# A change to a kernel

A Trainium2 kernel in Tile. Each change is traced through the code before it is run; then its result is given, and at the end why.

## The inputs

From the reference program:

~~~python
D_MODEL = 2048
BATCH = 1
SEQ = 512
DEPTH = 1
CHUNK = 64
N_META = 16
D_RWKV = 1024
RWKV_HEAD = 64
N_RWKV_HEADS = D_RWKV // RWKV_HEAD
D_DECAY_LORA = 64
D_AAA_LORA = 64
D_CONV = 1024
CONV_GROUP = 64
CONV_WIDTH = 3
RMS_EPS = 1e-6
LNX_EPS = 64e-5
RW_COLS = 4 * D_RWKV + D_DECAY_LORA + D_AAA_LORA
CV_COLS = 4 * D_CONV
IN_COLS = RW_COLS + CV_COLS
D_MIX = D_RWKV + D_CONV
kernel_name = "hymba_rwkv7_shortconv_block"
_drawn_inputs = setup_inputs
def setup_inputs(seed: int = 0) -> dict:
    key = jax.random.key(seed)
    ks = jax.random.split(key, 20)
    f32 = jnp.float32
    x = jax.random.normal(ks[0], (BATCH, SEQ, D_MODEL), f32)
    meta_tokens = jax.random.normal(ks[1], (N_META, D_MODEL), f32)
    norm_in_g = 1.0 + 0.05 * jax.random.normal(ks[2], (DEPTH, D_MODEL), f32)
    w_in = jax.random.normal(ks[3], (DEPTH, D_MODEL, IN_COLS), f32) * D_MODEL ** -0.5
    mu_shift = jax.random.uniform(ks[4], (DEPTH, RW_COLS), f32)
    w0 = jax.random.uniform(ks[5], (DEPTH, D_RWKV), f32, minval=-6.0, maxval=1.0)
    w_lora_up = jax.random.normal(ks[6], (DEPTH, D_DECAY_LORA, D_RWKV), f32) * D_DECAY_LORA ** -0.5
    a0 = 0.1 * jax.random.normal(ks[7], (DEPTH, D_RWKV), f32)
    a_lora_up = jax.random.normal(ks[8], (DEPTH, D_AAA_LORA, D_RWKV), f32) * D_AAA_LORA ** -0.5
    k_k = 0.85 + 0.05 * jax.random.normal(ks[9], (DEPTH, D_RWKV), f32)
    k_a = 1.0 + 0.05 * jax.random.normal(ks[10], (DEPTH, D_RWKV), f32)
    r_k = 0.1 * jax.random.normal(ks[11], (DEPTH, N_RWKV_HEADS, RWKV_HEAD), f32)
    lnx_g = 1.0 + 0.05 * jax.random.normal(ks[12], (DEPTH, D_RWKV), f32)
    lnx_b = 0.01 * jax.random.normal(ks[13], (DEPTH, D_RWKV), f32)
    conv_w = jax.random.normal(ks[14], (DEPTH, CONV_WIDTH, D_CONV), f32) * CONV_WIDTH ** -0.5
    w_out = jax.random.normal(ks[15], (DEPTH, D_MIX, D_MODEL), f32) * D_MIX ** -0.5
    norm_f_g = 1.0 + 0.05 * jax.random.normal(ks[16], (D_MODEL,), f32)
    return {"x": x, "meta_tokens": meta_tokens, "norm_in_g": norm_in_g, "w_in": w_in,
            "mu_shift": mu_shift, "w0": w0, "w_lora_up": w_lora_up, "a0": a0,
            "a_lora_up": a_lora_up, "k_k": k_k, "k_a": k_a, "r_k": r_k,
            "lnx_g": lnx_g, "lnx_b": lnx_b, "conv_w": conv_w, "w_out": w_out,
            "norm_f_g": norm_f_g}
def setup_inputs(seed=0):
    import zlib
    import numpy as np
    out = dict(_drawn_inputs(seed))
    spreads = {}
    factors = {'w_lora_up': 3.754,
     'a0': 5.063,
     'k_k': 12.272,
     'k_a': 3.761,
     'lnx_g': 3.981,
     'lnx_b': 28.445}
    for name, (base, spread) in spreads.items():
        noise = np.random.default_rng([zlib.crc32(name.encode()), seed]).standard_normal(out[name].shape)
        drawn = base * np.exp(spread * noise) if base else spread * noise
        out[name] = __import__('jax').numpy.asarray(drawn.astype(out[name].dtype))
    for name, factor in factors.items():
        out[name] = (out[name] * factor).astype(out[name].dtype)
    return out
~~~

## The kernel

This version passes the check below. Parts that the changes do not touch are left out, as marked.

~~~python
from contextlib import ExitStack, nullcontext
import numpy as np
import concourse.bass as bass
import concourse.tile as tile
from concourse import mybir
from concourse._compat import with_exitstack
F32 = mybir.dt.float32
F32R = mybir.dt.float32r
I32 = mybir.dt.int32
AF = mybir.ActivationFunctionType
ALU = mybir.AluOpType
AX = mybir.AxisListType
PSUM = bass.MemoryType.PSUM
DRAM = bass.MemoryType.DRAM
P = 128
DM = 2048
KT = DM // P
SEQ = 512
META = 16
L = SEQ + META
CH = 64
NCH = SEQ // CH + 1
LP = NCH * CH
NPAIR = 8
ALPHA = -0.3032653298563167
RMS_EPS = 1e-6
LNX_EPS = 64e-5
C_ID, C_GM, C_BM, C_HS, C_ON = 0, 128, 384, 512, 514
C_N = 515
V_NG, V_MU, V_W0, V_A0, V_KK, V_KA, V_LG, V_LB, V_RK, V_CW = 0, 16, 49, 57, 65, 73, 81, 89, 97, 105
V_N = 129
BLK = CH * 16 + 16
OPW = 9 * CH
O_AR, O_KK, O_BR, O_X, O_V, O_B, O_K = 0, 128, 256, 320, 384, 448, 512
SCR = NCH * 8 * BLK + 64
FW = dict(
    evac=34, start=1062, lora=2200, gram=8000, gram_b=13500, gram2=5500, misc=2000, v=2000, vt=1000, solve=24500, solve_first=30000,
    tr=3200, lev=3000, cp=4200, out=1500, begin=19500, p=2900, u=2900, s=5200, last=3700, mix=2600,
)
AHEAD, WEIGHTS = 6000, 3000
SLOT, XROW, OUT_AT = 1152, 640, 112
# ... lines 42 to 64 left out
def hymba_kernel(ctx: ExitStack, tc: tile.TileContext, xt, xtok, front, w_in, w_out, pv, lup, cst, msk, gf, out):
    nc = tc.nc
    ctx.enter_context(tc.manual_schedule(engines={mybir.EngineType.PE}))
    cp = ctx.enter_context(tc.tile_pool(name="cp", bufs=1))
    dp = ctx.enter_context(tc.tile_pool(name="dp", bufs=2, space=DRAM))
    wp = ctx.enter_context(tc.tile_pool(name="wp", bufs=3))
    pvt = cp.tile([P, V_N], F32, name="pvt")
    mhalf = cp.tile([P, 8], F32, name="mhalf")
    nc.gpsimd.memset(mhalf, -0.5)
    opd = [dp.tile([NCH * P * OPW], F32, tag=f"opd{j}", name=f"opd{j}", bufs=1) for j in range(NPAIR)]
    rbd = [dp.tile([P, SEQ], F32, tag=f"rbd{j}", name=f"rbd{j}", bufs=1) for j in range(NPAIR)]
    gated = [dp.tile([P, SEQ], F32, tag=f"gated{j}", name=f"gated{j}", bufs=1) for j in range(NPAIR)]
    yd = dp.tile([2 * NPAIR * CH, SEQ], F32, tag="yd", name="yd", bufs=1)
    mixd = {j: dp.tile([P, SEQ], F32, tag=f"mixd{j}", name=f"mixd{j}", bufs=1) for j in range(NPAIR, KT)}
    def col(off, i=0):
        return pvt[:, off + i : off + i + 1]
    def rsqrt(y, v):
        nc.gpsimd.tensor_tensor(out=y, in0=v, in1=mhalf[:, 0 : v.shape[1]], op=ALU.pow)
# ... lines 83 to 94 left out
    N_IN = len(stream)
    def column(j):
        what = plan[j][0]
        return {"B": 0, "gc": 0, "v": 80, "g": 80, "h": 80}.get(what, 16)
# ... lines 99 to 101 left out
    def slot(name, at):
        t = wp.tile([P, SLOT], F32R, tag="w", name=name, bufs=6)
        return t[:, at : at + 512], t[:, at + 512 : at + 1024]
    def slot_of(q):
        if q >= 2 * N_IN:
            return slot(f"w{q}", OUT_AT)
        n = q // 2
        return slot(f"w{q}", column(n % 4 if n < 8 else n // 2))
    def split_w(q, rq, eng):
        hi, lo = slot_of(q)
        nc.scalar.copy(hi, rq)
        low[q] = eng.tensor_tensor(out=lo, in0=rq, in1=hi.bitcast(F32), op=ALU.subtract).ins
        quarters[q] = (hi, lo)
    def prefetch(upto):
        while state["next"] < min(upto, len(stream) if chain else N_IN):
            j = state["next"]
            raw = chain[j - N_IN] if j >= N_IN else wp.tile([P, 1024], F32, tag="raw", name=f"wr{j}", bufs=3)
            state["dma"] = nc.sync.dma_start(raw, stream[j]).ins
            with tc.high_priority(offset=WEIGHTS):
                for q in range(2):
                    split_w(2 * j + q, raw[:, q * 512 : (q + 1) * 512], nc.gpsimd if q and 10 < j < N_IN else nc.vector)
            state["next"] = j + 1
    keep = ctx.enter_context(tc.tile_pool(name="keep", bufs=1, side="right"))
    ph2 = ExitStack()
    cq = ph2.enter_context(tc.tile_pool(name="cq", bufs=1, side="right", reuse_waits="tile"))
    ph1 = ExitStack()
    xp = ph1.enter_context(tc.tile_pool(name="xp", bufs=1))
    xh = xp.tile([P, KT, XROW], F32R, name="xh")
    xl = xp.tile([P, KT, XROW], F32R, name="xl")
    rs = xp.tile([P, L], F32, name="rs")
    la = cq.tile([P, 2, L], F32R, name="la")
    ones = cq.tile([P, P + 2], F32R, name="ones")
    omm = cq.tile([P, 33], F32, name="omm")
    hv = cq.tile([P, 6, 8], F32, name="hv")
    hl = cp.tile([P, 2, 8], F32, name="hl")
    smask = cq.tile([P, NCH, CH], F32, name="smask")
    cs = cq.tile([P, C_N], F32, name="cs")
    ms = cq.tile([P, CH], I32, name="ms")
    ident = cs[:, C_ID : C_ID + P]
    gmask = cs[:, C_GM : C_GM + 256].rearrange("p (h c) -> p h c", h=2)
    pm = ph1.enter_context(tc.tile_pool(name="pm", bufs=4, space=PSUM))
    pz = ph1.enter_context(tc.tile_pool(name="pz", bufs=2, space=PSUM))
    pi = ph1.enter_context(tc.tile_pool(name="pi", bufs=1, space=PSUM))
    scr_x = [dp.tile([SCR], F32, tag=f"sx{b}", name=f"sx{b}", bufs=1) for b in range(2)]
    tp = ph1.enter_context(tc.tile_pool(name="tp", bufs=1))
    def tr(name, dt=F32):
        return cq.tile([P, LP], dt, tag="tr", name=name, bufs=5)
    def tm(name):
        return tp.tile([P, L], F32, tag="tm", name=name, bufs=3)
    warm = tp.tile([P, 1], F32, name="warm")
    nc.gpsimd.memset(warm, 0.0)
    cold = tp.tile([P, 512], F32, tag="tm", name="cold", bufs=3)
    nc.vector.memset(cold, 0.0)
    pwarm = pi.tile([P, 512], F32, tag="ser", name="pwarm")
    for _ in range(2):
        nc.tensor.matmul(pwarm, cold[:, 0:P], cold, start=True, stop=True)
    accd = cq.tile([P, L], F32, tag="k", name="accd")
    raw = {}
    def view(tag, n):
        dims = {
            "v": [P, LP], "vs": [P, NCH, CH], "ar": [P, NCH, 2, CH], "bk": [P, NCH, 3, CH], "g": [P, SEQ],
            "r0": [P, SEQ], "xT0": [P, NCH, CH], "xT1": [P, NCH, CH], "e1": [P, NCH, CH + 1], "bt": [P, 2, NCH - 1, CH],
        }.get(tag, [P, 2, NCH, P])
        t = cq.tile(dims, F32, tag=tag, name=f"in_{tag}")
        return bass.AP(tensor=t.tensor, offset=t.offset, ap=[list(t.ap[0]), [1, n]])
    def load_x(tag, a, n):
        t = view(tag, n * L)
        nc.sync.dma_start(t.rearrange("p (k l) -> p k l", k=n), xt[:, a : a + n, :])
        for k in range(n):
            raw[a + k] = t[:, k * L : (k + 1) * L]
    def split_x(kt, cols=slice(0, L)):
        gain = ng[:, kt : kt + 1]
        nc.scalar.activation(xh[:, kt, cols], raw[kt][:, cols], AF.Copy, scale=gain)
        return nc.vector.scalar_tensor_tensor(
            out=xl[:, kt, cols], in0=raw[kt][:, cols], scalar=gain, in1=xh[:, kt, cols].bitcast(F32),
            op0=ALU.mult, op1=ALU.subtract,
        ).ins
    def square_x(kt, first=False):
        sq = accd if first else tr(f"sqx{kt}")[:, 0:L]
        nc.scalar.activation(sq, raw[kt], AF.Square)
        if not first:
            nc.vector.tensor_tensor(out=accd, in0=accd, in1=sq, op=ALU.add)
    def load_w(n, tag):
        t = view(tag, 512)
        nc.sync.dma_start(t, stream[n][:, 512:1024])
        return t
    def split_piece(n, a, t):
        hi, lo = quarters[2 * n]
        cols = slice(a, a + t.shape[1])
        nc.scalar.copy(hi[:, cols], t)
        nc.vector.tensor_tensor(out=lo[:, cols], in0=t, in1=hi[:, cols].bitcast(F32), op=ALU.subtract)
    for n in range(4):
        quarters[2 * n] = slot_of(2 * n)
    F0, F1, F2 = KT + P + L, 4 * P + L, 8 * P + 2 * L
    fr = [view("bt", F0), view("r0", 3 * P), view("bk", F1), view("gt0", F2)]
    o = 0
    for t in fr:
        nc.sync.dma_start(t, front[:, o : o + t.shape[1]])
        o += t.shape[1]
    ng = fr[0]
    raw[0], raw[1] = fr[0][:, KT + P : F0], fr[2][:, 4 * P : F1]
    for k in range(2):
        raw[2 + k] = fr[3][:, 8 * P + k * L : 8 * P + (k + 1) * L]
    later_w = [load_w(0, "g")]
    load_x("gt1", 4, 4)
    later_w += [load_w(1, "xT1"), load_w(2, "e1"), load_w(3, "xT0")]
    nc.scalar.activation(warm, warm, AF.Tanh)
    load_x("ar", 8, 2)
    load_x("v", 10, 1)
    load_x("vs", 11, 1)
    nc.sync.dma_start(pvt, pv)
    with tc.manual_schedule(engines={mybir.EngineType.DVE, mybir.EngineType.Activation}):
        split_piece(0, 0, fr[0][:, KT : KT + P])
        split_x(0, slice(0, L // 2))
        split_x(0, slice(L // 2, L))
        for n in (1, 2, 3):
            split_piece(n, 0, fr[1][:, (n - 1) * P : n * P])
        split_x(1)
        for n in range(4):
            split_piece(n, P, fr[2][:, n * P : (n + 1) * P])
        for kt in (2, 3):
            split_x(kt)
            if kt == 2:
                for n in range(4):
                    split_piece(n, 2 * P, fr[3][:, 2 * n * P : 2 * (n + 1) * P])
        split_w(1, later_w[0], nc.vector)
        for kt in range(4, 8):
            split_x(kt)
        split_w(3, later_w[1], nc.vector)
        square_x(2, True)
        square_x(3)
        for n in (2, 3):
            split_w(2 * n + 1, later_w[n], nc.vector)
        square_x(0)
        square_x(1)
        head = split_x(8)
    with tc.issue_after(head):
        state["next"] = 4
        prefetch(6)
        for kt in range(9, 12):
            split_x(kt)
            square_x(kt - 5)
        load_x("gt0", 12, 4)
        for kt in range(12, KT):
            split_x(kt)
            square_x(kt - 5)
        for kt in range(KT - 5, KT):
            square_x(kt)
    nc.sync.dma_start(cs, cst)
    nc.sync.dma_start(ms, msk)
    zt = tm("zt")
    nc.gpsimd.memset(zt, 0.0)
    for b in range(2):
        for o, n in ((0, 293), (293, 292)):
            nc.sync.dma_start(scr_x[b][P * o : P * (o + n)].rearrange("(p f) -> p f", p=P), zt[:, 0:n])
    nc.gpsimd.memset(smask, 1.0)
    nc.gpsimd.memset(smask[:, :, 0:1], 0.0)
    with tc.issue_after(head):
        nc.vector.tensor_scalar(
            out=omm, in0=pvt[:, V_MU : V_MU + 33], scalar1=-1.0, scalar2=1.0, op0=ALU.mult, op1=ALU.add
        )
        for d, off in (
            (hv[:, 0], V_W0), (hv[:, 1], V_A0), (hv[:, 2], V_KK), (hv[:, 3], V_KA),
            (hv[:, 5], V_RK), (hl[:, 0], V_LG), (hl[:, 1], V_LB),
        ):
            nc.vector.tensor_scalar(
                out=d, in0=pvt[:, off : off + 8], scalar1=0.5, scalar2=None, op0=ALU.mult
            )
        nc.vector.tensor_scalar(
            out=hv[:, 4], in0=pvt[:, V_KA : V_KA + 8], scalar1=-0.5, scalar2=1.0, op0=ALU.mult, op1=ALU.add
        )
    nc.scalar.copy(ones, cs[:, C_BM : C_BM + P + 2])
    HALF = SEQ // 2
    FULL = ((0, HALF), (HALF, L))
    TAIL = ((0, HALF), (HALF, SEQ + 2))
    REAL = ((0, SEQ),)
    PLACED = ((0, SEQ, META), (SEQ, SEQ + 2, META - 2), (SEQ + 2, L, 0))
    def steps(ps, ranges, k4, q, ks=range(4), rs_=range(2)):
        hi, lo = quarters[q]
        for r, (a, b) in enumerate(ranges):
            if r not in rs_:
                continue
            for k in ks:
                kt = 4 * k4 + k
                w = slice(k * P, (k + 1) * P)
                for n, (ww, xx) in enumerate(((hi, xh), (hi, xl), (lo, xh))):
                    nc.tensor.matmul(
                        ps[r], ww[:, w], xx[:, kt, a:b], start=(kt == 0 and n == 0), stop=(kt == KT - 1 and n == 2)
                    )
                    yield (b - a) * 0.43
    def banks(ranges, name, pool, tag):
        return [pool.tile([P, b - a], F32, tag=tag, name=f"ps_{name}_{r}") for r, (a, b) in enumerate(ranges)]
    def main(j, ranges, name):
        prefetch(2 * j + 4)
        ps = banks(ranges, name, pm, "main")
        for k4 in range(4):
            if k4 == 1:
                prefetch(2 * j + 5)
            for r in (1, 0) if name[0] == "k" else range(len(ranges)):
                yield from steps(ps, ranges, k4, 4 * j + k4, rs_=(r,))
        return ps
    def scaled(ranges, ps, dst, base):
        for (a, b), p in zip(ranges, ps):
            for c, d, t in PLACED:
                c0, d0 = max(a, c), min(b, d)
                if c0 < d0:
                    o = t + c0 - c - base
                    nc.vector.tensor_tensor(
                        out=dst[:, o : o + d0 - c0], in0=p[:, c0 - a : d0 - a], in1=rs[:, c0:d0], op=ALU.mult
                    )
    def shift_full(ps, m, name, dst):
        pr = cq.tile([P, L + 1], F32, tag="pr", name=f"pr_{name}", bufs=2)
        nc.gpsimd.memset(pr[:, 0:1], 0.0)
        scaled(FULL, ps, pr, -1)
        sh = tm(f"sh_{name}")[:, 0:L]
        nc.scalar.activation(sh, pr[:, 0:L], AF.Copy, scale=col(V_MU, m))
        for (a, b), d in dst:
            nc.vector.scalar_tensor_tensor(
                out=d, in0=pr[:, a + 1 : b + 1], scalar=omm[:, m : m + 1], in1=sh[:, a:b], op0=ALU.mult, op1=ALU.add
            )
    def shift_real(ps, m, name, dst):
        pr = cq.tile([P, L + 1], F32, tag="pr", name=f"pr_{name}", bufs=2)
        scaled(TAIL, ps, pr, 14)
        sh = tm(f"sh_{name}")[:, 0:SEQ]
        nc.scalar.activation(sh, pr[:, 1 : SEQ + 1], AF.Copy, scale=col(V_MU, m))
        nc.vector.scalar_tensor_tensor(
            out=dst, in0=pr[:, 2 : SEQ + 2], scalar=omm[:, m : m + 1], in1=sh, op0=ALU.mult, op1=ALU.add
        )
    def padded(t):
        return (((0, META), t[:, 0:META]), ((META, L), t[:, CH:LP]))
    def gate(g, name):
        th = tm(f"th_{name}")[:, 0:SEQ]
        nc.scalar.activation(th, g, AF.Tanh, scale=0.5)
        nc.vector.scalar_tensor_tensor(out=g, in0=th, scalar=1.0, in1=g, op0=ALU.add, op1=ALU.mult)
    def use_lora(ps):
        pre = tm("lora_pre")[:, 0:L]
        shift_full(ps, 32, "lora", (((0, L), pre),))
        th = tr("lora_th")[0:64, 0:L]
        al = tr("lora_al")[0:64, 0:L]
        nc.scalar.activation(th, pre[0:64], AF.Tanh)
        nc.vector.tensor_copy(al, pre[64:128])
        for j, t in enumerate((th, al)):
            nc.scalar.copy(la[0:64, j], t)
            nc.vector.tensor_tensor(out=la[64:128, j], in0=t, in1=la[0:64, j].bitcast(F32), op=ALU.subtract)
    got = {}
    def behind_of(what):
        return tc.issue_after(state.pop(what)) if what in state else nullcontext()
    def use(what, i, ps):
        if what == "lora":
            use_lora(ps)
        elif what in ("k", "v"):
            t = cq.tile([P, LP], F32, tag=what, name=f"{what}{i}")
            nc.gpsimd.memset(t[:, META:CH], 0.0)
            shift_full(ps, tile_of[what] + i, f"{what}{i}", padded(t))
            got[what, i] = t
        elif what in ("r", "g"):
            t = cq.tile([P, SEQ], F32, tag=f"r{i % 2}" if what == "r" else "g", name=f"{what}{i}")
            shift_real(ps, tile_of[what] + i, f"{what}{i}", t)
            if what == "g":
                gate(t, f"r{i}")
                later(14000, lambda: nc.sync.dma_start(gated[i], t))
            got[what, i] = t
        elif what == "C":
            u = tm(f"u{i}")
            scaled(TAIL, ps, u, 14)
            got[what, i] = u
        elif what == "h":
            u = got["C", i]
            hh = tm(f"hh{i}")
            with behind_of("turned"):
                scaled(TAIL, ps, hh, 14)
            n = SEQ + 2
            nc.gpsimd.tensor_tensor(out=u[:, 0:n], in0=u[:, 0:n], in1=hh[:, 0:n], op=ALU.mult)
            cv = tp.tile([P, SEQ], F32, tag="cw", name=f"cv{i}")
            nc.scalar.activation(cv, u[:, 0:SEQ], AF.Copy, scale=col(V_CW, i))
            for j in (1, 2):
                nc.vector.scalar_tensor_tensor(
                    out=cv, in0=u[:, j : j + SEQ], scalar=col(V_CW, 8 * j + i), in1=cv, op0=ALU.mult, op1=ALU.add
                )
            got[what, i] = cv
            if i == 0:
                nc.gpsimd.tensor_tensor(out=cv, in0=cv, in1=got["B", 0], op=ALU.mult)
        elif what == "B":
            b = tm(f"b{i}")[:, 0:SEQ] if i else cq.tile([P, SEQ], F32, name="b0")
            with behind_of("split"):
                scaled(REAL, ps, b, META)
            got[what, i] = b
            if i:
                nc.gpsimd.tensor_tensor(out=got["h", i], in0=got["h", i], in1=b, op=ALU.mult)
        else:
            cv = got["h", i]
            g = tm(f"gc{i}")[:, 0:SEQ]
            with behind_of("split"):
                scaled(REAL, ps, g, META)
            gate(g, f"c{i}")
            o = direct.get(8 + i, cv)
            nc.vector.scalar_tensor_tensor(out=o, in0=cv, scalar=0.5, in1=g, op0=ALU.mult, op1=ALU.mult)
            if o is cv:
                later(9000, lambda: nc.sync.dma_start(mixd[8 + i], cv))
        ready.add((what, i))
    ready = set()
    direct = {}
    def token_scale_sums():
        pss = pi.tile([P, 8], F32, tag="misc", name="pss")
        for j, (a, b) in enumerate(((0, 128), (128, 256), (256, 384), (384, 512), (512, L))):
            nc.tensor.matmul(pss[0 : b - a, j : j + 1], accd[:, a:b], cs[:, C_ON : C_ON + 1], start=True, stop=True)
        var = tp.tile([P, 3, 8], F32, tag="nv", name="var0")
        nc.gpsimd.memset(var[:, 0], 1.0)
# ... lines 410 to 413 left out
        yb = cq.tile([P, 5, P], F32, tag="gt0", name="yb")
        for a, b in ((0, 4), (4, 5)):
            rsqrt(var[:, 1, a:b], var[:, 0, a:b])
            nc.gpsimd.tensor_copy(yb[:, a:b], var[:, 1, a:b].unsqueeze(2).to_broadcast([P, b - a, P]))
        return yb
    def token_scale(yb, part):
        prs = pi.tile([P, 512], F32, tag="misc", name="prs")
        if part == 0:
            for j in range(4):
                nc.tensor.transpose(prs[:, j * P : (j + 1) * P], yb[:, j], ident)
            nc.vector.tensor_copy(rs[:, 0:512], prs)
        else:
            nc.tensor.transpose(prs[:, 0:META], yb[0:META, 4], ident[0:META, 0:META])
            nc.vector.tensor_copy(rs[:, 512:L], prs[:, 0:META])
    def mains():
        pa = banks(FULL, "lora", pm, "main")
        pb = banks(FULL, "k0", pz, "tz")
        pc = banks(TAIL, "r0", pm, "main")
        pd = [pi.tile([P, SEQ], F32, tag="ser", name="ps_B0")]
        four = ((pa, FULL), (pb, FULL), (pc, TAIL), (pd, REAL))
# ... lines 434 to 461 left out
        use("B", 0, pd)
        for j in range(4, len(plan)):
            what, i = plan[j]
            rg = FULL if what in ("k", "v") else REAL if what in ("B", "gc") else TAIL
            ps = yield from main(j, rg, f"{what}{i}")
            if what == "B" and i < 4 or (what, i) == ("gc", 0):
                state["split"] = low[4 * j + 4]
# ... lines 469 to 472 left out
    def later(ns, fn):
        pending.append((clock[0] + ns, fn))
        pending.sort(key=lambda e: e[0])
    def run_pending(upto):
        while pending and pending[0][0] <= upto:
            fn = pending.pop(0)[1]
            with tc.issue_after(state["dma"]):
                fn()
    def step():
        t = next(flow, None)
        if t is None:
            run_pending(float("inf"))
        else:
            clock[0] += t
            run_pending(clock[0])
        return t
    def fill(ns):
        while ns > 0:
            seen = len(ready)
            t = step()
            if t is None:
                return
            ns -= t
            if len(ready) > seen:
                ns += FW["evac"]
    def until(*key):
        while key not in ready:
            step()
    def low_rank(i, j, up, w0, name, pad):
# ... lines 502 to 504 left out
        for a, b in ((0, 272), (272, L)):
            z = pz.tile([P, b - a], F32, tag="tz", name=f"{name}_{a}")
            nc.tensor.matmul(z, hi[:, j], la[:, j, a:b], start=True, stop=False)
            nc.tensor.matmul(z, lo[:, j], la[:, j, a:b], start=False, stop=True)
            with tc.high_priority(offset=AHEAD):
                if a == 0:
                    nc.scalar.activation(t[:, 0:META], z[:, 0:META], AF.Tanh, bias=w0, scale=0.5)
                    nc.scalar.activation(t[:, CH : 5 * CH], z[:, META:272], AF.Tanh, bias=w0, scale=0.5)
                else:
                    nc.scalar.activation(t[:, 5 * CH : LP], z, AF.Tanh, bias=w0, scale=0.5)
            fill(FW["lora"])
        return t
    def ahead():
        return tc.high_priority(offset=AHEAD)
    def c3(t):
        return t.rearrange("p (c s) -> p c s", s=CH)
    def lora_up(i):
        raw = cq.tile([P, 2, P], F32, tag="lur", name=f"lur{i}")
        hi = cq.tile([P, 2, P], F32R, tag="luh", name=f"luh{i}")
        lo = cq.tile([P, 2, P], F32R, tag="lul", name=f"lul{i}")
        nc.sync.dma_start(raw, lup[i])
        nc.scalar.copy(hi, raw)
        nc.vector.tensor_tensor(out=lo, in0=raw, in1=hi.bitcast(F32), op=ALU.subtract)
        return hi, lo
    def split(t, name, n):
        hi = tr(f"{name}_h", F32R)[:, 0:n]
        lo = tr(f"{name}_l", F32R)[:, 0:n]
        nc.scalar.copy(hi, t)
        nc.vector.tensor_tensor(out=lo, in0=t, in1=hi.bitcast(F32), op=ALU.subtract)
        return hi, lo
    heads = [(h, slice(64 * h, 64 * h + 64), slice(64 - 64 * h, 128 - 64 * h)) for h in range(2)]
    place = [(i % 2) * 4 + i // 2 for i in range(NPAIR)]
    dd = keep.tile([P, NCH, NPAIR], F32, name="dd")
    def spot(i, row, rows_n, c0, cn, step, o, n):
        d = opd[i]
        return bass.AP(
            tensor=d.tensor, offset=d.offset + (c0 * P + row) * OPW + o, ap=[[OPW, rows_n], [step * P * OPW, cn], [1, n]]
        )
    def stash(i, src, o, n, row=0, rows_n=P, c0=0, cn=NCH, step=1):
        nc.sync.dma_start(spot(i, row, rows_n, c0, cn, step, o, n), src)
    def behind(dst, src):
        with tc.issue_after(state["dma"]):
            nc.sync.dma_start(dst, src)
    def stash_later(ns, *a):
        later(ns, lambda: stash(*a))
    def prepare(i):
        p = i % 2
        until("k", i)
        k = got["k", i]
        ar = cq.tile([P, NCH, 2, CH], F32, tag="ar", name=f"ar{i}")
        bk = cq.tile([P, NCH, 3, CH], F32, tag="bk", name=f"bk{i}")
        e1 = cq.tile([P, NCH, CH + 1], F32, tag="e1", name=f"e1{i}")
        up = lora_up(i)
        fill(FW["start"] if i else 6700)
        tz = low_rank(i, 0, up, hv[:, 0, i : i + 1], f"tz{i}", -1.0)
        ta = low_rank(i, 1, up, hv[:, 1, i : i + 1], f"ta{i}", 0.0)
        nc.gpsimd.tensor_scalar(out=tz, in0=tz, scalar1=1.0, scalar2=None, op0=ALU.add)
        cc = tr(f"cc{i}")
        nc.vector.tensor_tensor_scan(cc, smask.rearrange("p c s -> p (c s)"), tz, 0.0, op0=ALU.mult, op1=ALU.add)
        nc.gpsimd.memset(e1[:, :, 0:1], 1.0)
        nc.scalar.activation(e1[:, :, 1 : CH + 1], c3(cc), AF.Exp, scale=ALPHA)
        e2 = tr(f"e2{i}")
        nc.scalar.activation(e2, cc, AF.Exp, scale=-ALPHA)
        te = tr(f"te{i}")
        nc.vector.scalar_tensor_tensor(out=te, in0=ta, scalar=1.0, in1=e2, op0=ALU.add, op1=ALU.mult)
        nc.vector.scalar_tensor_tensor(
            out=bk[:, :, 0], in0=c3(k), scalar=hv[:, 2, i : i + 1], in1=c3(te), op0=ALU.mult, op1=ALU.mult
        )
        nc.scalar.copy(bk[64:128, :, 2], bk[64:128, :, 0])
        nc.gpsimd.tensor_scalar(
            out=ta, in0=ta, scalar1=hv[:, 3, i : i + 1], scalar2=hv[:, 4, i : i + 1], op0=ALU.mult, op1=ALU.add
        )
        nc.vector.scalar_tensor_tensor(
            out=ar[:, :, 0], in0=c3(k), scalar=col(V_KK, i), in1=e1[:, :, 0:CH], op0=ALU.mult, op1=ALU.mult
        )
        nc.vector.tensor_tensor(out=ta, in0=ta, in1=k, op=ALU.mult)
        nc.vector.tensor_tensor(out=bk[:, :, 1], in0=c3(ta), in1=c3(e2), op=ALU.mult)
        nc.gpsimd.tensor_copy(dd[:, :, place[i]], e1[:, :, CH])
        nc.gpsimd.memset(ar[:, 0, 1], 0.0)
        until("r", i)
        r = got["r", i]
        nc.vector.tensor_tensor(
            out=ar[:, 1:NCH, 1], in0=c3(r), in1=e1[:, 1:NCH, 1 : CH + 1], op=ALU.mult
        )
        nc.vector.scalar_tensor_tensor(
            out=r, in0=r, scalar=hv[:, 5, i : i + 1], in1=ta[:, CH:LP], op0=ALU.mult, op1=ALU.mult
        )
        sq = tr(f"sq{i}")
        nc.scalar.activation(sq, k, AF.Square, scale=col(V_KK, i))
        sqh, sql = split(sq, f"sq{i}", LP)
        rh, rl = split(r, f"rk{i}", SEQ)
        fill(FW["gram_b" if p else "gram"])
        gt = cq.tile([P, 2, NCH, P], F32, tag=f"gt{p}", name=f"gt{i}")
        def gram(z, c, c0):
            for h, hs, ho in heads:
                nc.tensor.matmul(
                    z[h][:, c - c0],
                    bk[hs, c, h : h + 2, :].rearrange("p a s -> p (a s)"),
                    ar[hs, c].rearrange("p a s -> p (a s)"),
                    start=True, stop=True,
                )
        def masked(z, c0, c1):
            with ahead():
                for h in range(2):
                    nc.vector.tensor_tensor(
                        out=gt[:, h, c0:c1],
                        in0=z[h],
                        in1=gmask[:, h].unsqueeze(1).to_broadcast([P, c1 - c0, P]),
                        op=ALU.mult,
                    )
        za = [pz.tile([P, 4, P], F32, tag="tz", name=f"g{i}_0_{h}") for h in range(2)]
        zc = [pi.tile([P, 4, P], F32, tag=("misc", "ser")[h], name=f"g{i}_4_{h}") for h in range(2)]
        for c in range(8):
            gram(za if c < 4 else zc, c, c // 4 * 4)
        masked(za, 0, 4)
        masked(zc, 4, 8)
        fill(FW["gram2"])
        ze = [pz.tile([P, P + 288 * (1 - h)], F32, tag="tz", name=f"g{i}_8_{h}") for h in range(2)]
        gram([z[:, 0:P].unsqueeze(1) for z in ze], 8, 8)
        n2 = tr(f"n2{i}")
        zn = pi.tile([2, 288], F32, tag="misc", name=f"n2_{i}")
        zs = ((zn, 0, 288), (ze[0][0:2, P : P + 288], 288, LP))
        for z, a, b in zs:
            nc.tensor.matmul(z, ones[:, P : P + 2], sqh[:, a:b], start=True, stop=False)
            nc.tensor.matmul(z, ones[:, P : P + 2], sql[:, a:b], start=False, stop=True)
        zb = pi.tile([P, SEQ], F32, tag="ser", name=f"zb{i}")
        nc.tensor.matmul(zb, ones[:, 0:P], rh, start=True, stop=False)
        nc.tensor.matmul(zb, ones[:, 0:P], rl, start=False, stop=True)
        with ahead():
            for z, a, b in zs:
                nc.scalar.copy(n2[0:2, a:b], z)
            masked([z[:, 0:P].unsqueeze(1) for z in ze], 8, 9)
        nc.scalar.copy(r, zb)
        fill(FW["misc"])
        bt = cq.tile([P, NCH - 1, 2, CH // 2, 2], F32, tag="bt", name=f"bt{i}")
        for a in range(2):
            nc.vector.transpose(bt[:, :, :, :, a], bk[:, 0 : NCH - 1, a].rearrange("p c (t s) -> p c t s", t=2))
        sg = dp.tile([SCR], F32, tag="sg", name=f"sg{i}")
        sn = dp.tile([2 * LP], F32, tag="sn", name=f"sn{i}")
        sx = scr_x[i % 2]
        def rows(t, h):
            return bass.AP(tensor=t.tensor, offset=t.offset + h * 4 * BLK, ap=[[CH, CH], [8 * BLK, NCH], [1, CH]])
        def blocks(t):
            return bass.AP(tensor=t.tensor, offset=t.offset, ap=[[BLK, 8 * NCH], [CH, 16], [1, 16]])
        behind(
            bass.AP(tensor=sn.tensor, offset=sn.offset, ap=[[CH, 2], [P, NCH], [1, CH]]), c3(n2[0:2])
        )
        for h in range(2):
            behind(rows(sg, h), gt[64 * h : 64 * h + 64, h, :, 0:CH])
        NB = 8 * NCH
        d = cq.tile([NB, 256], F32, tag="d", name=f"d{i}").rearrange("p (s t) -> p s t", t=16)
        stash_later(1500, i, ar.rearrange("p c a s -> p c (a s)"), O_AR, 2 * CH)
        for h, hs, ho in heads:
            stash_later(5500 + 1000 * h, i, gt[ho, h], O_KK, 2 * CH, 64 * h, 64)
            stash_later(7500 + 1000 * h, i, gt[hs, h, :, CH:P], O_BR, CH, 64 * h, 64)
        nd = cq.tile([NB, 16], F32, tag="nd", name=f"nd{i}")
        behind(d, blocks(sg))
        behind(nd, sn.rearrange("(p s) -> p s", s=16))
        y = cq.tile([NB, 256], F32, tag="y", name=f"y{i}").rearrange("p (s t) -> p s t", t=16)
        nc.gpsimd.memset(y, 0.0)
        nc.vector.tensor_scalar(out=nd, in0=nd, scalar1=1e-24, scalar2=None, op0=ALU.max)
        nc.vector.reciprocal(nd, nd)
        yf = y.rearrange("p s t -> p (s t)")
        df = d.rearrange("p s t -> p (s t)")
        prod = tr(f"prod{i}")[0:NB, 0:512]
        tt = cq.tile([NB, 64], F32, tag="tt", name=f"tt{i}")
        nc.vector.tensor_copy(yf[:, 0:256:17], nd)
        nc.vector.tensor_tensor(out=tt[:, 0:8], in0=df[:, 1:256:34], in1=nd[:, 0:16:2], op=ALU.mult)
        nc.vector.tensor_tensor(out=yf[:, 1:256:34], in0=tt[:, 0:8], in1=nd[:, 1:16:2], op=ALU.mult)
        def sub(x, r0, c0, dims):
            return bass.AP(tensor=x.tensor, offset=x.offset + r0 * 16 + c0, ap=[list(x.ap[0])] + dims)
        for m in (2, 4, 8):
            for b in range(16 // (2 * m)):
                o = b * 2 * m
                pq = prod[:, : m * m * m].rearrange("p (i j k) -> p i j k", i=m, j=m)
                tq = tt[:, : m * m]
                nc.vector.tensor_tensor(
                    out=pq,
                    in0=sub(d, o, o + m, [[16, m], [0, m], [1, m]]),
                    in1=sub(y, o + m, o + m, [[0, m], [1, m], [16, m]]),
                    op=ALU.mult,
                )
                nc.vector.tensor_reduce(
                    out=tq.rearrange("p (i j) -> p i j", i=m), in_=pq, op=ALU.add, axis=AX.X
                )
                nc.vector.tensor_tensor(
                    out=pq,
                    in0=sub(y, o, o, [[16, m], [0, m], [1, m]]),
                    in1=bass.AP(tensor=tq.tensor, offset=tq.offset, ap=[list(tq.ap[0]), [0, m], [1, m], [m, m]]),
                    op=ALU.mult,
                )
                nc.vector.tensor_reduce(out=sub(y, o, o + m, [[16, m], [1, m]]), in_=pq, op=ALU.add, axis=AX.X)
        xT = cq.tile([P, NCH, CH], F32, tag=f"xT{p}", name=f"xT{i}")
        xo = cq.tile([P, 4, CH], F32, tag=f"xo{p}", name=f"xo{i}")
        def load_inverse():
            for h in range(2):
                nc.sync.dma_start(xT[64 * h : 64 * h + 64], rows(sx, h))
                nc.sync.dma_start(
                    xo[64 - 64 * h : 128 - 64 * h],
                    bass.AP(
                        tensor=sx.tensor, offset=sx.offset + (8 + 4 * h) * BLK,
                        ap=[[CH, CH], [16 * BLK, 4], [1, CH]],
                    ),
                )
        later((22500 if i == 1 else 20500) if p else 29000, lambda: nc.sync.dma_start(blocks(sx), y))
        later((24500 if i == 1 else 22500) if p else 33000, load_inverse)
        for h, hs, ho in heads:
            for b in range(2):
                for t in range(2):
                    stash_later(
                        9000 + 900 * (4 * h + 2 * b + t), i, bt[64 * h + 32 * b : 64 * h + 32 * b + 32, :, t].rearrange("p c s a -> p c (s a)"),
                        O_B + 64 * b, 64, 64 * h + 32 * t, 32, 0, NCH - 1,
                    )
        until("v", i)
        v = got["v", i]
        nc.vector.tensor_tensor(out=r, in0=r, in1=v[:, CH:LP], op=ALU.mult)
        later(12500, lambda: nc.sync.dma_start(rbd[i], r))
        fill(FW["v"])
        vs = cq.tile([P, NCH, CH], F32, tag="vs", name=f"vs{i}")
        nc.vector.transpose(vs.rearrange("p c s -> p (c s)"), v)
        for b in range(4):
            for t in range(2):
                stash_later(
                    14000 + 1000 * (2 * b + t), i, vs[32 * b : 32 * b + 32, :, 32 * t : 32 * t + 32], O_V + 32 * (b % 2), 32,
                    64 * (1 - b // 2) + 32 * t, 32,
                )
        fill(FW["vt"])
        return dict(gt=gt, xT=xT, xo=xo, i=i)
    def invert(two):
        first = two[0]["i"]
        both = range(2)
        fill(FW["solve"] + 2400 * (first == 2) if first else FW["solve_first"])
        run_pending(float("inf"))
        def wide(name):
            return tr(name)[:, 0 : 8 * CH].rearrange("p (q k s) -> p q k s", q=2, s=CH)
        xn = [tr(f"xn{t['i']}") for t in two]
        with ahead():
            for q in both:
                state["turned"] = nc.vector.transpose(
                    xn[q][:, CH:LP], two[q]["xT"][:, 1:NCH].rearrange("p c s -> p (c s)")
                ).ins
        fill(FW["tr"])
        z = [pz.tile([P, 2, 4, CH], F32, tag="tz", name=f"t{first}_{e}") for e in range(2)]
# ... lines 748 to 760 left out
        z = [pz.tile([P, 2, 4, CH], F32, tag="tz", name=f"z{first}_{e}") for e in range(2)]
# ... lines 762 to 771 left out
        with ahead():
            for q in both:
                xT, xo = two[q]["xT"], two[q]["xo"]
                for e in range(2):
                    nc.vector.copy_predicated(
                        xT[:, 2 - e : NCH : 2], ms.unsqueeze(1).to_broadcast([P, 4, CH]), z[e][:, q]
                    )
                nc.vector.transpose(xn[q][:, CH:LP], xT[:, 1:NCH].rearrange("p c s -> p (c s)"))
            for q in both:
                xT, xo = two[q]["xT"], two[q]["xo"]
# ... lines 782 to 785 left out
        z = [pz.tile([P, 2, 4, 32], F32, tag="tz", name=f"t2{first}_{e}") for e in range(2)]
# ... lines 787 to 800 left out
        z = [pz.tile([P, 2, 4, 32], F32, tag="tz", name=f"z2{first}_{e}") for e in range(2)]
# ... lines 802 to 816 left out
        def put_inverse():
            for t in two:
                if t["i"] % 2 == 0:
                    stash(t["i"], t["xT"], O_X, CH)
                else:
                    for h, hs, ho in heads:
                        stash(t["i"], t["xT"][hs], O_X, CH, 64 - 64 * h, 64)
        later(5500, put_inverse)
        fill(FW["out"] if first < NPAIR - 2 else FW["begin"])
    def load_chunk(ch, c, pairs, ops):
        n = OPW if c < NCH - 1 else O_B
        for i in pairs:
            t = ch.tile([P, OPW], F32, tag=f"ct{i}", name=f"ct{i}_{c}", bufs=2)
            nc.sync.dma_start(t[:, 0:n], spot(i, 0, P, c, 1, 1, 0, n))
            ops[c, i] = t
    def recur(ch):
# ... lines 833 to 836 left out
        for c in range(NCH):
            last = c == NCH - 1
            z = [pz.tile([P, 2, 4, CH], F32, tag="tz", name=f"rz{c}_{e}") for e in range(2)]
# ... lines 840 to 850 left out
            pn = ch.tile([P, 2, 4, CH], F32, tag="pn", name=f"pn{c}", bufs=2)
# ... lines 852 to 863 left out
            u = ch.tile([P, 2, 4, CH], F32, tag="u", name=f"u{c}", bufs=2)
# ... lines 865 to 869 left out
            if not last:
                zs = pi.tile([P, NPAIR, CH], F32, tag="misc", name=f"zs{c}")
            if c:
                zy = pi.tile([P, NPAIR - 1, CH], F32, tag="ser", name=f"zy{c}")
            for k in range(4):
                for e in range(2):
                    t, j = ops[c, 2 * k + e], 4 * e + k
                    if not last:
                        bb = t[:, O_B : O_B + 2 * CH].rearrange("p (s a) -> p a s", a=2)
                        here += [(zs, j, bb[:, 0], 0, u[:, e, k], 0, 2), (zs, j, bb[:, 1], 0, t[:, O_V : O_V + CH], 1, 2)]
                    if c and j < NPAIR - 1:
                        there += [
# ... lines 882 to 885 left out
                    elif c:
# ... lines 887 to 890 left out
                        ]
            for n in range(max(len(here), len(there))):
                if n < len(here):
                    d, j, t, o, x, a, b = here[n]
                    for h, hs, ho in heads:
                        w = t[hs, o : o + CH] if o else t[hs]
                        nc.tensor.matmul(d[hs, j], w, x[hs], start=(a == 0), stop=(a == b - 1))
                if n < len(there):
                    d, j, x, o, t, a, b = there[n]
                    for h, hs, ho in heads:
# ... lines 901 to 903 left out
            if not last:
                new = ch.tile([P, NPAIR, CH], F32, tag="st", name=f"st{c}", bufs=2)
                scale = dd[:, c].unsqueeze(2).to_broadcast([P, NPAIR, CH])
                with ahead():
                    if c:
                        nc.vector.tensor_tensor(out=new, in0=zs, in1=st, op=ALU.add)
                    nc.vector.tensor_tensor(out=new, in0=new if c else zs, in1=scale, op=ALU.mult)
                st = new
            if c:
                norm(ch, (zy, z[0][:, 0, 0:1]), c)
            fill(FW["s"])
    def norm(ch, zs, c):
        nv = ch.tile([P, 4, NPAIR], F32, tag="nv", name=f"nv{c}", bufs=2)
        yc = ch.tile([P, NPAIR, CH], F32, tag="yc", name=f"yc{c}", bufs=2)
        yt = ch.tile([P, NPAIR * CH], F32, tag="yt", name=f"yt{c}", bufs=2)
        def spread(j):
            return nv[:, j].unsqueeze(2).to_broadcast([P, NPAIR, CH])
        for z, j in zip(zs, (slice(0, NPAIR - 1), slice(NPAIR - 1, NPAIR))):
            nc.vector.tensor_reduce(out=nv[:, 0, j], in_=z, op=ALU.add, axis=AX.X)
            nc.vector.scalar_tensor_tensor(
# ... lines 924 to 934 left out
        def put():
            for b in range(4):
                nc.sync.dma_start(
                    bass.AP(
                        tensor=yd.tensor,
                        offset=yd.offset + (b // 2) * NPAIR * CH * SEQ + (c - 1) * CH + 32 * (b % 2),
                        ap=[[SEQ, 32], [32 * SEQ, 2 * NPAIR], [1, 32]],
                    ),
                    yt[32 * b : 32 * b + 32].rearrange("p (t s) -> p t s", s=32),
                )
# ... lines 945 to 950 left out
    with tc.tile_pool(name="ch", bufs=1, side="right", reuse_waits="tile") as ch:
        recur(ch)
    pp = ctx.enter_context(tc.tile_pool(name="pp", bufs=1, side="right", reuse_waits="tile"))
    mix = [pp.tile([P, 4, SEQ], F32, tag=f"R{m}", name=f"mix{m}") for m in range(4)]
# ... lines 955 to 958 left out
    gp = pt.enter_context(tc.tile_pool(name="gp", bufs=1, side="right", reuse_waits="tile"))
    parts = {}
    HT = SEQ // 2
    T0, T1 = slice(0, HT), slice(HT, SEQ)
    def split_mix(j):
        n = HT if j < NPAIR else SEQ
        parts[j] = [pp.tile([P, n], F32R, name=f"m{a}{j}") for a in range(2)]
        mh, ml = parts[j]
        raw = mix[j // 4][:, j % 4]
        if j < NPAIR:
            rb = gp.tile([P, SEQ], F32, tag="rb", name=f"rb{j}", bufs=3)
            gg = gp.tile([P, SEQ], F32, tag="gg", name=f"gg{j}", bufs=3)
# ... lines 971 to 984 left out
    def quarter(k, tk, q):
        return mix[2 * k + q][:, :, tk]
    def sums(q):
        a11, a21, a12, a22 = quarter(0, T0, q), quarter(0, T1, q), quarter(1, T0, q), quarter(1, T1, q)
        nc.vector.tensor_tensor(out=a22, in0=a22, in1=a21, op=ALU.subtract)
        nc.vector.tensor_tensor(out=a21, in0=a11, in1=a21, op=ALU.subtract)
        nc.vector.scalar_tensor_tensor(out=a11, in0=a22, scalar=-1.0, in1=a11, op0=ALU.mult, op1=ALU.subtract)
        nc.vector.scalar_tensor_tensor(out=a12, in0=a11, scalar=-1.0, in1=a12, op0=ALU.mult, op1=ALU.subtract)
# ... lines 993 to 1001 left out
    px = ctx.enter_context(tc.tile_pool(name="px", bufs=1, side="right", reuse_waits="tile"))
    def new_chain(half, g):
        return (px if g < 3 else pw).tile([P, 1024], F32, tag=f"X{g}", name=f"x{half}{g}")
# ... lines 1005 to 1010 left out
    for _ in flow:
        pass
    prefetch(len(stream))
    ph1.close()
    pw = ctx.enter_context(tc.tile_pool(name="pw", bufs=1, reuse_waits="tile"))
    po = ctx.enter_context(tc.tile_pool(name="po", bufs=8, space=PSUM, reuse_waits="tile"))
    ssq = pw.tile([P, 92], F32, name="ssq")[:, 0:20].rearrange("p (a b) -> p a b", b=5)
    fv = pw.tile([P, 4, 3], F32, name="fv")
    sform = {
        (f, q): [pw.tile([P, 4, HT], F32R, tag=f"{f}{q}{a}", name=f"{f}{q}{a}") for a in range(2)]
        for q in range(2) for f in forms
    }
    xa = [pw.tile([P, 1024], F32, name=f"xa{t}") for t in range(4)]
    def split_form(f, q):
        k, tk = forms[f]
        x = mix[k + q][:, :, tk]
        hi, lo = sform[f, q]
        nc.scalar.copy(hi, x)
        nc.vector.tensor_tensor(out=lo, in0=x, in1=hi.bitcast(F32), op=ALU.subtract)
    LEFT = {"M1": 0, "M2": T0, "M7": "S3", "Q6": "S5", "P5": "S1", "P4": T1, "M3": "S4"}
# ... lines 1031 to 1036 left out
    U = {unit: u for u, unit in enumerate(units)}
    right, straight = {}, {}
    def left(prod, jj, part, s):
        w = LEFT[prod]
        tk = slice(s * P, (s + 1) * P)
        if isinstance(w, str):
            return sform[w, jj // 4][part][:, jj % 4, tk]
        if w == 0:
            return parts[jj][part][:, tk]
        return parts[NPAIR + jj][part][:, w][:, tk]
    def rows_of(half, k, col, g):
        return w_out[2 * half + col, 4 * k + g]
    def begin_chain(half, g):
        if half or g == 3:
            chain[g] = new_chain(half, g)
        nc.sync.dma_start(chain[g], rows_of(half, 0, 0, g))
    def request(half, k, col, g):
        t = wp.tile([P, 1024], F32, tag="raw", name=f"wo{half}{k}{col}{g}", bufs=3)
        state["dma"] = nc.sync.dma_start(t, rows_of(half, k, col, g)).ins
        straight[half, k, col, g] = t
    def add_by_transfer(half, k, col, g):
        nc.gpsimd.dma_start(chain[g], rows_of(half, k, col, g), accum_op=ALU.add)
    def add(t, *block):
        x, y = straight[block], t()
        nc.vector.tensor_tensor(out=y, in0=y, in1=x, op=ALU.add)
    def split_unit(unit, t, home=None):
        for q in range(2):
            rq = t()[:, q * 512 : (q + 1) * 512]
            if home is None:
                hi, lo = slot(f"o{U[unit]}_{q}", OUT_AT)
            else:
                hi, lo = home[q]
            nc.scalar.copy(hi, rq)
            nc.vector.tensor_tensor(out=lo, in0=rq, in1=hi.bitcast(F32), op=ALU.subtract)
            right[unit, q] = (hi, lo)
    def here(t, n):
        return xa[t][:, n * 512 : (n + 1) * 512] if n < 2 else xb[n - 2][:, t]
    def onto(t, n, ps, op):
        h = here(t, n)
        nc.vector.tensor_tensor(out=h, in0=h, in1=ps, op=op)
    def squares(t, n, part=None):
        o = slice(0, 512) if part is None else slice(256 * part, 256 * part + 256)
        sq = pw.tile([P, 512], F32, tag="sqj", name=f"sqj{n}_{t}_{part}")
        j = (0, 1, 3, 2)[n] + (part or 0)
        nc.scalar.activation(sq[:, o], here(t, n)[:, o], AF.Square, scale=DM**-0.5, accum_out=ssq[:, t, j : j + 1])
    def gain(t, n, eng, o=slice(0, 512)):
        h = here(t, n)[:, o]
        eng.tensor_tensor(out=h, in0=h, in1=gfb[:, n * 512 : (n + 1) * 512][:, o], op=ALU.mult)
    def product(unit, bank, s_):
        half, prod, g = unit
        for s in s_:
            for q in range(2):
                jj = 2 * g + q
                hi, lo = right[unit, q]
                for n, (m, w) in enumerate(((0, hi), (0, lo), (1, hi))):
                    nc.tensor.matmul(
                        bank[s], left(prod, jj, m, s), w, start=(jj == 0 and n == 0), stop=(jj == 7 and n == 2)
                    )
    shared = []
    def close(half, prod, z):
        n = 2 * half
        if prod == "M1":
            shared[:] = [pw.tile([P, 512], F32, tag=f"sh{s}", name=f"sh{half}{s}") for s in range(2)]
# ... lines 1100 to 1125 left out
    def at(u, fn, *args):
        calls.setdefault(max(u, -1), []).append((fn, args))
    def load_xa(t):
        behind(xa[t], xtok[t * P : (t + 1) * P, 0:1024])
    xb, gfs = [], []
    def load_xb(m):
        xb.append(pp.tile([P, 4, 512], F32, tag=f"R{2 + m}", name=f"xb{m}"))
        c = 1024 + 512 * m
        behind(xb[m], xtok[:, c : c + 512].rearrange("(t p) c -> p t c", p=P))
    def load_gain():
        gfs.append(pp.tile([P, 4, 512], F32, tag="R0", name="gfb").rearrange("p a b -> p (a b)"))
        behind(gfs[0], gf.partition_broadcast(P))
    def gain(t, n, eng, o=slice(0, 512)):
        h = here(t, n)[:, o]
        eng.tensor_tensor(out=h, in0=h, in1=gfs[0][:, n * 512 : (n + 1) * 512][:, o], op=ALU.mult)
    def load_home(g):
        request(1, 1, 0, g)
        f = ("S1", "S3", "S4", "S5")[g]
        tiles = [
            pw.tile([P, 4, HT], F32R, tag=f"{f}0{a}", name=f"home{g}{a}").rearrange("p a b -> p (a b)") for a in range(2)
        ]
        split_unit(
            (1, "M2", g), passing(1, 1, 0, g),
            [(tiles[0][:, 512 * q : 512 * q + 512], tiles[1][:, 512 * q : 512 * q + 512]) for q in range(2)],
        )
    def passing(*block):
        return lambda: straight[block]
    def chained(g):
        return lambda: chain[g]
# ... lines 1155 to 1197 left out
    LATE = {"M1": 2, "M7": 2, "M3": 2, "Q6": 3}
    z = {}
    for u, unit in enumerate(units):
# ... lines 1201 to 1205 left out
        if g == 0:
            z[prod] = [po.tile([P, 512], F32, tag="o", name=f"{prod}{half}{s}") for s in range(2)]
# ... lines 1208 to 1214 left out
    def row_part(t, n):
        w = fv[:, t, 0:1]
        nc.vector.tensor_reduce(out=w, in_=ssq[:, t, 0:n], op=ALU.add, axis=AX.X)
        nc.vector.tensor_scalar(out=w, in0=w, scalar1=RMS_EPS, scalar2=None, op0=ALU.add)
    scales = {}
    def row_scale(t, n, eng=nc.gpsimd):
        f = fv[:, t]
        w, v, r = f[:, 0:1], f[:, 1:2], f[:, 2:3]
        eng.tensor_scalar(out=v, in0=ssq[:, t, n : n + 1], scalar1=w, scalar2=None, op0=ALU.add)
        rsqrt(r, v)
        scales[t] = r
    def finish(t, ns):
        r = scales[t]
        o = out[t * P : (t + 1) * P]
        for n in ns:
            if n:
                x, a, b = here(t, n), 512 * n, 512 * n + 512
                nc.vector.scalar_tensor_tensor(out=x, in0=x, scalar=r, in1=gfb[:, a:b], op0=ALU.mult, op1=ALU.mult)
            else:
                x, a, b = xa[t], 0, 1024
                nc.scalar.activation(x, x, AF.Copy, scale=r)
            nc.sync.dma_start(o[:, a:b], x)
    def finish_last(t):
        r = scales[t]
        o = out[t * P : (t + 1) * P]
        nc.vector.tensor_scalar(out=here(t, 2), in0=here(t, 2), scalar1=r, scalar2=1.0, op0=ALU.mult, op1=ALU.mult)
        nc.sync.dma_start(o[:, 1024:1536], here(t, 2))
        nc.scalar.activation(here(t, 0), here(t, 0), AF.Copy, scale=r)
        nc.scalar.dma_start(o[:, 0:512], here(t, 0))
        nc.gpsimd.tensor_scalar(out=here(t, 3), in0=here(t, 3), scalar1=r, scalar2=1.0, op0=ALU.mult, op1=ALU.mult)
        nc.vector.tensor_scalar(out=here(t, 1), in0=here(t, 1), scalar1=r, scalar2=1.0, op0=ALU.mult, op1=ALU.mult)
        nc.sync.dma_start(o[:, 512:1024], here(t, 1))
        nc.scalar.dma_start(o[:, 1536:DM], here(t, 3))
    with tc.manual_schedule(engines={mybir.EngineType.DVE, mybir.EngineType.Activation, mybir.EngineType.Pool}):
        end = po.tile([P, 512], F32, tag="o", name="end")
# ... lines 1250 to 1263 left out
        ends = [po.tile([P, 256], F32, tag="o", name=f"end{part}") for part in range(2)]
# ... lines 1265 to 1293 left out
    def cols(a):
        return np.asarray(a).reshape(-1, P).T
    def swapped(a, first, last):
        a = np.array(cols(a))
        a[:, first:last] = np.roll(a[:, first:last], CH, 0)
        return a
# ... lines 1300 to 1318 left out
def kernel(**inputs):
# ... lines 1320 to 1323 left out
    for name, a in _layout(inputs).items():
        a = np.ascontiguousarray(a)
        arrays[f"in_{name}_dram"] = a
        args.append(
            nc.dram_tensor(f"in_{name}_dram", a.shape, mybir.dt.from_np(a.dtype), kind="ExternalInput").ap()
        )
    args.append(nc.dram_tensor("out_0_dram", (SEQ, DM), F32, kind="ExternalOutput").ap())
# ... lines 1331 to 1335 left out
~~~

## The check

Each version is built for the chip and then run in the instruction-level simulator with its race detector on. The run must end, and the outputs must be finite and agree with the reference within bounds. A version can fail by a data race, a semaphore race, a deadlock, NaN or inf, wrong values, a read of memory that it has not written, or a refusal by the build. The simulator fills memory that was never written with NaN and refuses most reads of bytes that still belong to an earlier tile. Tile gives a tile its slot at its first write; tiles of one tag take their slots in the order in which the code first writes them, while other ready work may be reordered; a deadlock over slots is found when the kernel is built.

## Change 1, to the kernel above

~~~diff
--- before.py
+++ after.py
@@ -297,7 +297,7 @@
         for k4 in range(4):
             if k4 == 1:
                 prefetch(2 * j + 5)
-            for r in (1, 0) if name[0] == "k" else range(len(ranges)):
+            for r in range(len(ranges)):
                 yield from steps(ps, ranges, k4, 4 * j + k4, rs_=(r,))
         return ps
     def scaled(ranges, ps, dst, base):
@@ -614,16 +614,17 @@
                     )
         za = [pz.tile([P, 4, P], F32, tag="tz", name=f"g{i}_0_{h}") for h in range(2)]
         zc = [pi.tile([P, 4, P], F32, tag=("misc", "ser")[h], name=f"g{i}_4_{h}") for h in range(2)]
-        for c in range(8):
-            gram(za if c < 4 else zc, c, c // 4 * 4)
+        ze = pm.tile([P, 2, P], F32, tag="main", name=f"g{i}_8")
+        ze = [ze[:, h : h + 1] for h in range(2)]
+        for c in range(NCH):
+            gram((za, zc, ze)[c // 4], c, c // 4 * 4)
         masked(za, 0, 4)
         masked(zc, 4, 8)
+        masked(ze, 8, 9)
         fill(FW["gram2"])
-        ze = [pz.tile([P, P + 288 * (1 - h)], F32, tag="tz", name=f"g{i}_8_{h}") for h in range(2)]
-        gram([z[:, 0:P].unsqueeze(1) for z in ze], 8, 8)
         n2 = tr(f"n2{i}")
-        zn = pi.tile([2, 288], F32, tag="misc", name=f"n2_{i}")
-        zs = ((zn, 0, 288), (ze[0][0:2, P : P + 288], 288, LP))
+        zn = [pool.tile([2, 288], F32, tag=t, name=f"n2_{i}_{t}") for pool, t in ((pi, "misc"), (pz, "tz"))]
+        zs = ((zn[0], 0, 288), (zn[1], 288, LP))
         for z, a, b in zs:
             nc.tensor.matmul(z, ones[:, P : P + 2], sqh[:, a:b], start=True, stop=False)
             nc.tensor.matmul(z, ones[:, P : P + 2], sql[:, a:b], start=False, stop=True)
@@ -633,7 +634,6 @@
         with ahead():
             for z, a, b in zs:
                 nc.scalar.copy(n2[0:2, a:b], z)
-            masked([z[:, 0:P].unsqueeze(1) for z in ze], 8, 9)
         nc.scalar.copy(r, zb)
         fill(FW["misc"])
         bt = cq.tile([P, NCH - 1, 2, CH // 2, 2], F32, tag="bt", name=f"bt{i}")
~~~

### Trace

1. The diff, hunk by hunk.
- Hunk 1 (`main`): the "k" jobs issue range 0 before range 1 in each `k4`; touches the first-write order of the two `pm` "main" tiles of a k job.
- Hunk 2a (`prepare`): `ze` becomes one tile `[P, 2, P]` F32 in `pm`, tag "main", sliced per head; chunk 8 of `gram` joins the loop over `range(NCH)`; `masked(ze, 8, 9)` moves before `fill(FW["gram2"])`.
- Hunk 2b: the two "tz" tiles `ze[h]` go; `zn` becomes two `[2, 288]` tiles, in `pi` "misc" and `pz` "tz".
- Hunk 3: the late `masked(..., 8, 9)` under `ahead()` is removed.

2. Hunk 1. Does accumulation change? `steps` sets `start=(kt == 0 and n == 0)` and `stop=(kt == KT - 1 and n == 2)` per range. `banks(FULL, ...)` gives two tiles, `[P, 256]` and `[P, 272]` F32, 1024 and 1088 bytes, each padded to its own bank. With `k4 = 0`, range 0 starts at kt 0 in its bank and range 1 starts at kt 0 in the other; `k4 = 3` ends both at kt 15. The groups are in separate banks, so neither `start` clears the other's bits. Only the order of issue and of slot assignment changes, and each tile still waits for a free slot at its first write.

3. Hunk 2a, indices. `NCH = 512 // 64 + 1 = 9`.
- c = 0: `za`, c0 = 0, output `za[h][:, 0]`.
- c = 5: `zc`, c0 = 4, output `zc[h][:, 1]`.
- c = 8: `8 // 4 = 2`, `ze`, c0 = 8, output `ze[h][:, 0]`.

`ze[h]` has shape `[P, 1, P]`, so `z[h][:, 0]` is `[P, 128]`, at byte 0 for h = 0 and byte 512 for h = 1. In `masked`, `gt[:, h, 8:9]`, `z[h]` and the broadcast mask are all `[P, 1, P]`. Both halves are written by `gram` before `masked(ze, 8, 9)` reads them, and that op has one PSUM input on VectorE, which is legal.

4. Which PE rows do the two c = 8 matmuls use? `heads` gives `hs = slice(0, 64)` for h = 0 and `slice(64, 128)` for h = 1. The operands are `bk[hs, c, h : h + 2, :]` and `ar[hs, c]`, so K = 64, M = 2 × 64 = 128 and N = 128. The Trainium skill, "TensorE: Matmul & The Clock Gate", states that the row of the tile position comes from the partition where `lhsT` and `rhs` start, and that matmuls in distinct row groups run concurrently, a few nanoseconds apart. Head 0 is row tile 0 and head 1 is row tile 64. Each writes all 128 output partitions, that is all four quadrants.

5. Which banks do they write? In the passing code every `gram` destination is a list of one tile per head: `za[0]` and `za[1]`, `zc[0]` ("misc") and `zc[1]` ("ser"), and the old `ze[0]` and `ze[1]`. Two live tiles never share a bank. The new line `ze = pm.tile([P, 2, P], F32, tag="main", ...)` is 2 × 128 × 4 = 1024 bytes per partition, inside one 2 KiB bank, and both slices lie in it. At c = 8, `for h, hs, ho in heads` issues the row tile 0 matmul to bytes 0 to 511 and then at once the row tile 64 matmul to bytes 512 to 1023 of the same bank, on the same quadrants.

6. Does anything order the two? The byte ranges are disjoint. Tile serializes same-bank accesses of two different engines, but two TensorE instructions get queue order only, which does not suffice across row tiles. No `yield`, `fill` or other instruction lies between them, and `manual_schedule(engines={PE})` keeps them adjacent. The skill guarantees only that matmuls start and complete in program order, which leaves them overlapping. The Trainium skill, "PSUM — Partial Sum Buffer", states that different row tiles cannot access one bank at the same time, that software must synchronize them, and that two such writes of one tiling mode into one bank and quadrant raise the collision error at 4 or more fp32 columns. Here there are 128 columns. This is a PSUM bank conflict, and it occurs first in `prepare(0)` and again for every i up to 7.

7. Written-bits in the shared bank. Both matmuls carry `start=True, stop=True`. The second clears the bits of the whole bank but not the data, and nothing accumulates on head 0's half afterwards. The bits alone produce no wrong value.

8. Can the new "main" tile deadlock the build? `pm` has `bufs=4`. The flow in `main` holds at most two tiles in progress (FULL or TAIL) when `fill` stops in the middle of a job. The previous job's tiles are released by `scaled`, which `use` traces before the next job begins. That leaves at least two slots for `ze`. Its release needs only `masked(ze, 8, 9)`, which needs `gt` and the two matmuls, the same `gt` that `masked(za, 0, 4)` already needs at this point. One risk remains: `with behind_of("split")` and `with behind_of("turned")` put some `scaled` calls behind other VectorE instructions. `state["split"] = low[4 * j + 4]` names a `split_w` traced by an earlier `prefetch`, whose "w" slot is freed by matmuls of earlier jobs, ahead of `ze` in PE order. For i = 0, `pa` and `pc` take all four slots in `mains`, but `until("k", 0)` and `until("r", 0)` precede the gram. The lines of `mains` that set this order are partly left out. No cycle shows in the printed lines.

9. Hunk 2b, slots. "tz" has two slots, held by `za[0]` and `za[1]` until `masked(za, 0, 4)`; `zn[1]` then takes one, where the old code took two. `zn[0]` takes the single "misc" slot after `masked(zc, 4, 8)` releases `zc[0]`. The widths are 288 − 0 and 576 − 288 = 288, 1152 bytes each. Each group has `start=True` first, in a tile of its own. `nc.scalar.copy(n2[0:2, a:b], z)` covers columns 0 to 575 as before. ScalarE no longer shares a bank with VectorE's `masked` read.

10. Hunk 3. `gt[:, h, 8:9]` is now written earlier, still ahead of `behind(rows(sg, h), gt[...])` and the stashes, and Tile tracks that dependency. The bank total is unchanged at 4 + 2 + 2 = 8.

11. Weighing. The conflict of steps 5 and 6 follows from the printed lines on every schedule. A slot deadlock would be met earlier, at build, but step 8 finds no cycle, so it is only possible. The forecast is a PSUM bank conflict between the two row-tile matmuls into `g0_8`, reported as a data race.

Verdict before the run: it fails with a data race (chance of passing: 10 in 100).

### Result

The version failed with a data race.

~~~text
PsumBankConflict: PSUM bank conflict (core 0): PE WRITE(g0_8_1114) and the earlier PE WRITE(g0_8_1114) both use PSUM bank 3, partitions 0-31, and nothing orders them: the earlier instruction is PE instruction #574 and engine PE is only synchronized with PE instructions through #476. PSUM collision: two Tensor Engine matmuls from different row tiles (stationary operands at SBUF partitions 0 and 64, tiling mode 64x128) write the same PSUM bank quadrant (partitions 0-127 and 0-127) without ordering. The PE array runs different row tiles of one tiling mode concurrently; on trn2 this is NRT error 1004 (PSUM_COLLISION) at 4 or more fp32 columns per matmul and silently wrong sums at 1-2 columns.
Prior Instruction I-1131 :  PE Matmult out=[dt.float32@g0_8_1114_set:[[256, 128], [1, 128]]] in=[dt.float32@ar0_755_set+1024:[[1152, 64], [1, 128]], dt.float32@bk0_756_set+1536:[[1728, 64], [1, 128]]] start_tensor_calc=True stop_tensor_calc=True tile_size=(64, 128) tile_position=(0, 0) 
Current Instruction I-1132 :  PE Matmult out=[dt.float32@g0_8_1114_set+128:[[256, 128], [1, 128]]] in=[dt.float32@ar0_755_set+74752:[[1152, 64], [1, 128]], dt.float32@bk0_756_set+112192:[[1728, 64], [1, 128]]] start_tensor_calc=True stop_tensor_calc=True tile_size=(64, 128) tile_position=(64, 0)  update:S[PE_49]+=2
~~~

## Trying a fix

Steps 4 to 6 found this fault: the message's PE WRITE pair on `g0_8_1114`, bank 3, instructions I-1131 and I-1132, is that c = 8 pair at tile positions (0, 0) and (64, 0). This repair gives each head its own bank, while both tiles stay in `pm`.

~~~diff
--- before.py
+++ after.py
@@ -615,6 +615,5 @@
         za = [pz.tile([P, 4, P], F32, tag="tz", name=f"g{i}_0_{h}") for h in range(2)]
         zc = [pi.tile([P, 4, P], F32, tag=("misc", "ser")[h], name=f"g{i}_4_{h}") for h in range(2)]
-        ze = pm.tile([P, 2, P], F32, tag="main", name=f"g{i}_8")
-        ze = [ze[:, h : h + 1] for h in range(2)]
+        ze = [pm.tile([P, 1, P], F32, tag="main", name=f"g{i}_8_{h}") for h in range(2)]
         for c in range(NCH):
             gram((za, zc, ze)[c // 4], c, c // 4 * 4)
~~~

Two live PSUM tiles never share a bank, so the two row tiles no longer meet. The shapes in `gram` and `masked` stay the same. The risk is slots: a job in progress holds at most two of the four "main" slots, and the pair takes the other two, which earlier `scaled` reads release. A cycle through the left-out lines of `mains` or through `behind_of` is possible but unlikely. The bank total stays 8. Chance of passing: 87 in 100.

The patched version passed the check.

The run confirms that two one-bank tiles remove the conflict, and that the build finds no slot deadlock with both in `pm`; the patched version was not run on a chip. The patch cures the fault and keeps every hunk of the change, except that `ze` is no longer one tile sliced per head. Separate banks are one repair, not the only possible one: the rule also allows two matmuls that are synchronized, and keeping both tiles in `pm` is a choice of this patch. It gives up one more "main" slot while `ze` lives. The other hunks ran only together, so none is proven alone.

## Why change 1 failed

The rule comes from the Trainium skill, "PSUM — Partial Sum Buffer": different row tiles of one tiling mode must not write one bank and quadrant without synchronization. Before the change, one tile per head in `za`, `zc` and the old `ze` kept the two heads in separate banks. By the skill page a chip would be harmed too: error 1004 at 4 or more fp32 columns, and these matmuls write 128 (not run).

The trace in hindsight. Step 6 decided it, with steps 4 and 5 supplying the row tiles and the shared bank.

Step 8 rested partly on left-out lines of `mains`. The results settle its slot-deadlock doubt: the failing version was built and ran, and the patched version builds with two "main" tiles per `ze`. The repeat "for every i up to 7" in step 6 agrees with `NPAIR = 8`, but the calls of `prepare` are in left-out lines, and the run stopped at the first conflict. The patched version keeps the changes of steps 2, 9 and 10, which bears out in the simulator that together they do no harm.

To carry over. When per-head PSUM tiles are merged into slices of one tile, check the start partitions of the matmul operands that write them. Matmuls of one tiling mode from different row tiles, here partitions 0 and 64, that write the same quadrants with nothing ordering them need separate banks even when their columns are disjoint.
